# A change to a kernel

A Trainium2 kernel in Tile. Each change is traced through the code before it is run; then its result is given, and at the end why.

## The inputs

From the reference program:

~~~python
D_MODEL = 1024
BATCH = 1
SEQ = 256
DEPTH = 1
HEAD_DIM = 64
MOBA_HEADS = 8
NSA_HEADS = 8
NSA_GROUPS = 2
NSA_HPG = NSA_HEADS // NSA_GROUPS
N_HEADS_TOTAL = MOBA_HEADS + NSA_HEADS
MOBA_WIDTH = MOBA_HEADS * HEAD_DIM
NSA_WIDTH = NSA_HEADS * HEAD_DIM
NSA_KV_WIDTH = NSA_GROUPS * HEAD_DIM
MOBA_BLOCK = 256
MOBA_TOPK = 3
CMP_LEN = 32
CMP_STRIDE = 16
CMP_HIDDEN = 256
SEL_BLOCK = 64
SEL_TOPN = 16
WINDOW = 512
NUM_BUCKETS = 32
MAX_DISTANCE = 1024
Q_CHUNK = 64
EPS = 1e-6
NEG = -1e30
BIG = 1e30
SPLIT_SIZES = (MOBA_WIDTH, MOBA_WIDTH, MOBA_WIDTH, MOBA_WIDTH, NSA_WIDTH, NSA_KV_WIDTH, NSA_KV_WIDTH, NSA_KV_WIDTH, NSA_KV_WIDTH, NSA_KV_WIDTH, NSA_KV_WIDTH, 3 * NSA_HEADS, NSA_WIDTH, 2 * D_MODEL)
IN_WIDTH = sum(SPLIT_SIZES)
DEPTH_2 = 2
GRID_W = 64
CTX_LEN = 256
N_Q_HEADS = 8
N_KV_HEADS = 2
ATTN_WIDTH = N_Q_HEADS * HEAD_DIM
KV_WIDTH = 2 * N_KV_HEADS * HEAD_DIM
CONV_CH = D_MODEL - ATTN_WIDTH
CONF_K = 31
ROPE_AXIS_DIM = HEAD_DIM // 2
Q_BLOCK = 128
def setup_inputs(seed=0):
    out = dict(first_inputs(seed))
    for name, value in second_inputs(seed + 1).items():
        if name != "x":
            out[name + "_2"] = value
    for name, value in third_inputs(seed + 2).items():
        if name != "x":
            out[name + "_3"] = value
    return out
def setup_inputs(seed=0):
    import zlib
    import numpy as np
    out = dict(_drawn_inputs(seed))
    spreads = {}
    factors = {'q_norm_a': 2.928,
     'k_norm_a': 3.3,
     'q_norm_b': 4.051,
     'k_norm_cmp': 5.12,
     'k_norm_sel': 4.935,
     'k_norm_win': 4.574,
     'cmp_pos_k': 5.923,
     'cmp_pos_v': 2.68,
     'ev_q_g_2': 8.0,
     'ev_k_g_2': 8.0,
     'ev_ln_b_2': 4.265,
     'mem_norm_3': 8.0,
     'gla_gate_b_3': 3.329,
     'gla_out_norm_3': 13.427,
     'mem_qk_norm_3': 8.0,
     'conv_b_3': 2.91}
    for name, (base, spread) in spreads.items():
        noise = np.random.default_rng([zlib.crc32(name.encode()), seed]).standard_normal(out[name].shape)
        drawn = base * np.exp(spread * noise) if base else spread * noise
        out[name] = jnp.asarray(drawn.astype(out[name].dtype))
    for name, factor in factors.items():
        out[name] = (out[name] * factor).astype(out[name].dtype)
    return out
~~~

## The kernel

This version passes the check below. Parts that the changes do not touch are left out, as marked.

~~~python
import math
from contextlib import ExitStack
import numpy as np
import concourse.bass as bass
import concourse.tile as tile
from concourse import mybir
F32 = mybir.dt.float32
F32R = mybir.dt.float32r
I32 = mybir.dt.int32
U32 = mybir.dt.uint32
AF = mybir.ActivationFunctionType
OP = mybir.AluOpType
AX = mybir.AxisListType
PSUM = bass.MemoryType.PSUM
S, D, EPS, NEG = 256, 1024, 1e-6, -1e30
# ... lines 16 to 57 left out
    off, at = {}, 0
# ... lines 59 to 84 left out
        self.at, self.n, self.parts = {}, 0, []
# ... lines 86 to 88 left out
        self.at[name] = (self.n, a.shape[1], a.shape[0])
# ... lines 90 to 93 left out
        for (at, w, r), a in zip(self.at.values(), self.parts):
# ... lines 95 to 106 left out
def _tables(i):
    p = np.arange(128)
    c0 = Cols()
    c0.add("ident", np.eye(128))
# ... lines 111 to 161 left out
    row = np.repeat(np.arange(256 // 64), 64)
    col = np.tile(np.arange(64), 256 // 64)
    inv = 10000.0 ** (-np.arange(0, 32, 2, dtype=np.float32) / 32)
    ang = np.concatenate([row[:, None] * inv, col[:, None] * inv], 1).astype(np.float32)
# ... lines 166 to 185 left out
    same = (p[:, None] // 64) == (p[None, :] // 64)
# ... lines 187 to 191 left out
PS_BUFS = {"acc": 3, "o": 1, "gen": 3}
def PACE(n):
    return 0 if n < 2 else 2
class Parts:
    def __init__(self, pool, tag, dt, per=2):
        self.pool, self.tag, self.dt, self.per, self.tiles = pool, tag, dt, per, {}
# ... lines 198 to 201 left out
    def __getitem__(self, at):
        return self.part(at[1] // self.per)[(slice(None), at[1] % self.per) + tuple(at[2:])]
# ... lines 204 to 208 left out
class Kern:
    def __init__(self, tc, ctx, a, tabs):
        self.tc, self.nc, self.ctx, self.a, self.tabs = tc, tc.nc, ctx, a, tabs
        self.base = ctx.enter_context(tc.tile_pool(name="base", bufs=1))
        self.sm = ctx.enter_context(tc.tile_pool(name="small", bufs=2))
# ... lines 214 to 217 left out
        self.gens, self.gturn = [(self.ps, PS_BUFS["gen"])], 0
# ... lines 219 to 221 left out
        self.x = self.base.tile([128, 2, D], F32, name="x")
        for i in range(2):
            self.nc.sync.dma_start(self.x[:, i], a["x"][128 * i:128 * i + 128])
        self.ident, self.flip = self.t("ident"), self.t("flip")
        self.ones = self.base.tile([128, 128], F32, name="ones")
        self.nc.vector.memset(self.ones, 1.0)
# ... lines 228 to 231 left out
        for k, (at, w, r) in self.tabs[name].at.items():
# ... lines 233 to 241 left out
    def gen(self, name="gen"):
        at = self.gturn % sum(c for _, c in self.gens)
        self.gturn += 1
        for pool, c in self.gens:
            if at < c:
                return pool.tile([128, 512], F32, tag="gen", name=name, bufs=c)
            at -= c
    def small(self, n, name, dt=F32, p=128):
        return self.sm.tile([p, n], dt, name=name)
    def slab(self, n):
        at = self.turn % sum(c for _, c in self.rings)
# ... lines 253 to 261 left out
    def newton(self, x, n, pool=None):
        v = self.nc.vector
        h, y, q, p, i = ((pool or self.sm).tile([128, n], I32 if c == "i" else F32, name=f"rs_{c}{n}") for c in "hyqpi")
# ... lines 265 to 276 left out
    def rsqrt(self, ss, n, dim, pool=None):
        x = (pool or self.sm).tile([128, n], F32, name=f"rs_x{n}")
        self.nc.vector.tensor_scalar(x, ss, 1.0 / dim, EPS, op0=OP.mult, op1=OP.add)
        return self.newton(x, n, pool)
    def across(self, col, pool, name):
        n = col.shape[-1]
        if pool is None:
            d = self.sm.tile([128, 512], F32, tag="sq", name=name, bufs=1)[:, :128 * n].rearrange("p (n s) -> p n s", n=n)
        else:
            d = pool.tile([128, n, 128], F32, name=name, bufs=1)
        self.nc.vector.tensor_tensor(d, self.ident[:, None, :].to_broadcast([128, n, 128]),
                                     col[:, :, None].to_broadcast([128, n, 128]), op=OP.mult)
        p = self.gen(name)
        self.nc.tensor.matmul(p[:, :128 * n], self.ones, d.rearrange("p n s -> p (n s)"), start=True, stop=True)
        return p[:, :128 * n]
    def split(self, hi, lo, src, scale=1.0, eng=None):
        if scale == 1.0:
            self.nc.scalar.copy(hi, src)
            (eng or self.nc.vector).tensor_tensor(lo, src, hi.bitcast(F32), op=OP.subtract)
        else:
            self.nc.scalar.activation(hi, src, AF.Copy, scale=scale)
            self.nc.vector.scalar_tensor_tensor(lo, src, scale, hi.bitcast(F32), op0=OP.mult, op1=OP.subtract)
    def weights(self, key, g, chunks=None, by=None):
        for at, k0, nk, width in (OFF[key][g] if chunks is None else [OFF[key][g][c] for c in chunks]):
# ... lines 301 to 305 left out
            if by is not None:
                self.nc.gpsimd.tensor_tensor(w, w, by[:, None, :].to_broadcast([128, nk, width]), op=OP.mult)
# ... lines 308 to 317 left out
    def mm3(self, out, lh, ll, rh, rl, first, last):
# ... lines 319 to 321 left out
        mm(out, lh, rl, start=False, stop=last)
    def rows(self, key, g, xs, nkt, evac, ps=None, chunks=None, by=None):
# ... lines 324 to 327 left out
        for k0, nk, width, wh, wl in self.weights(key, g, chunks, by):
            for i, p in enumerate(ps):
                ts = slice(128 * i, 128 * i + 128)
# ... lines 331 to 336 left out
    def columns(self, key, g, xs, nkt, evac, m=128):
# ... lines 338 to 340 left out
        for k0, nk, width, wh, wl in self.weights(key, g):
            for i, p in enumerate(ps):
                for k in range(nk):
                    kt = k0 + k
                    c = slice(i * m, i * m + m)
# ... lines 346 to 348 left out
    def residual(self, key, xs, nkt, mrow=None, pool=None, hook=None, gain=None):
        nc = self.nc
        ns = self.norm_state(gain=gain, fp=pool)
        def evac(g):
            def f(i, p):
                c = slice(512 * g, 512 * g + 512)
# ... lines 355 to 362 left out
        if nch == 2:
            ps = self.four(key)
            ps = [ps[:2], ps[2:]]
            for c in range(2):
                for g in range(2):
                    by = None if mrow is None else mrow[:, 512 * g:512 * g + 512]
# ... lines 369 to 377 left out
    def norm_state(self, pool=None, tag="xl", gain=None, fp=None):
        ns = {"ss": self.sm.tile([128, 2, 2], F32, name="ss"), "at": (pool, tag), "gain": gain, "fp": fp, "xh": None}
# ... lines 380 to 382 left out
    def norm_half(self, ns, x, g):
# ... lines 384 to 389 left out
        ps = [self.gen("nt") for _ in range(2)]
        for t in range(2):
            j = self.sm.tile([128, 512], F32, tag="sq", name="sq", bufs=1)
            nc.scalar.activation(j, x[t][:, 512 * g:512 * g + 512], AF.Square, scale=1.0 / 32, accum_out=ns["ss"][:, t, g:g + 1])
            for k in range(4):
                c = 512 * g + 128 * k
                nc.tensor.transpose(ps[k // 2][:, k % 2 * S + 128 * t:k % 2 * S + 128 * t + 128], x[t][:, c:c + 128], self.ident)
        for i, p in enumerate(ps):
            k = 4 * g + 2 * i
            if ns["gain"] is None:
# ... lines 400 to 402 left out
                else:
                    nc.scalar.copy(ns["xt"].part(k // 2), src)
            else:
                f = ns["fp"].tile([128, 2, S], F32, tag="nf", name="nf", bufs=2)
                nc.scalar.activation(f[:, 0], p[:, :S], AF.Copy, scale=ns["gain"][:, k:k + 1])
# ... lines 408 to 433 left out
    def head_rstd(self, x, heads, dim, pool):
        n = 2 * heads
        sq = pool.tile([128, 2, heads * dim], F32, tag="hsq", name="hsq", bufs=1)
        self.nc.scalar.activation(sq, x, AF.Square)
        ss = self.small(n, f"hss{n}")
        self.nc.vector.tensor_reduce(ss.rearrange("p (t h) -> p t h", t=2), sq.rearrange("p t (h d) -> p t h d", d=dim),
                                     axis=AX.X, op=OP.add)
        return self.rsqrt(ss, n, dim).rearrange("p (t h) -> p t h", t=2)
    def scale_heads(self, out, x, r, dim):
        self.nc.vector.tensor_tensor(
            out.rearrange("p t (h d) -> p t h d", d=dim), x.rearrange("p t (h d) -> p t h d", d=dim),
            r[:, :, :, None].to_broadcast(list(r.shape) + [dim]), op=OP.mult)
    def turn_rows(self, out, rows, ncol, scale=None, flip=False):
        nc = self.nc
        for c in range(0, ncol, 2):
            m = min(2, ncol - c)
            p = self.gen("tr")
            for j in range(m):
                for t in range(2):
# ... lines 453 to 455 left out
                    else:
                        nc.tensor.transpose(o, r, self.ident)
            src = p[:, :m * S].rearrange("p (c s) -> p c s", s=S)
            if scale is None:
                nc.scalar.copy(out[:, c:c + m], src)
            else:
                nc.vector.tensor_scalar(out[:, c:c + m], src, scale, None, op0=OP.mult)
    def causal_probs(self, pool, q, k, bias):
        nc = self.nc
        p = [self.gen("sc") for _ in range(2)]
# ... lines 466 to 470 left out
        for i in range(2):
# ... lines 472 to 475 left out
            for j, (c, b) in enumerate(((slice(0, 128), bias[i][:, 128:]), (slice(128, 384), bias[i]))):
                nc.vector.tensor_tensor_reduce(out=l[:, c], in0=p[i][:, c], in1=b, scale=-1.0, scalar=3e38, op0=OP.add,
                                               op1=OP.min, accum_out=m[:, j:j + 1])
                nc.scalar.activation(e[:, c], l[:, c], AF.Exp, bias=m[:, j:j + 1], scale=-1.0, accum_out=s[:, j:j + 1])
            res.append((e, s))
        return res
    def turn_probs(self, pool, e):
        nc = self.nc
        p = self.gen("pt")
# ... lines 485 to 487 left out
        nc.scalar.copy(pt, p[:, :384])
        return pt
    def full_attention(self, pool, o, q, kk, v, nk):
# ... lines 491 to 493 left out
        hs = [slice(0, 64), slice(64, 128)]
        for tt in range(2):
            p = [self.gen("fsc") for _ in range(2)]
            for h in range(2):
                nc.tensor.matmul(p[h][:, :w], q[hs[h], 128 * tt:128 * tt + 128], kk[hs[h]], start=True, stop=True)
            for h in range(2):
# ... lines 500 to 506 left out
                q2 = self.gen("fpt")
                for i in range(nk):
                    nc.tensor.transpose(q2[:, 128 * i:128 * i + 128], e[:, 128 * i:128 * i + 128], self.ident)
                nc.scalar.copy(pt[h][:, :, 128 * tt:128 * tt + 128], q2[:, :w].rearrange("p (i s) -> p i s", i=nk))
        for i in range(nk):
            for h in range(2):
                nc.tensor.matmul(o[hs[h]], v(i, h), pt[h][:, i], start=i == 0, stop=i == nk - 1, tile_position=(0, 64 * h))
    def toeplitz(self, out, rel, line, nh, masked):
        nc = self.nc
        p = self.gen("line")
        nc.tensor.matmul(p[:nh, :384], rel, line, start=True, stop=True)
        with self.tc.tile_pool(name="toep", bufs=1) as pool:
# ... lines 519 to 526 left out
def block1(k):
# ... lines 528 to 531 left out
    with ExitStack() as cx:
        pl = cx.enter_context(tc.tile_pool(name="b1", bufs=1))
        at = cx.enter_context(tc.tile_pool(name="b1at", bufs=2))
        k.load_table("t1", pl)
        t = k.t
        with tc.tile_pool(name="b1n", bufs=1) as np_:
# ... lines 538 to 541 left out
        ea = ey.enter_context(tc.tile_pool(name="b1ea", bufs=1))
# ... lines 543 to 556 left out
        def row_group(g, out):
            def evac(i, p):
                nc.scalar.copy(out[:, i, :p.shape[-1]], p)
# ... lines 560 to 569 left out
        def compress():
# ... lines 571 to 574 left out
            for i, pos in enumerate(("pos_k", "pos_v")):
                p = [k.gen("kd"), k.gen("kd")]
# ... lines 577 to 580 left out
                pk = k.gen("kd")
                for g in range(2):
                    for tt in range(2):
                        nc.tensor.transpose(pk[:, 256 * g + 128 * tt:256 * g + 128 * tt + 128],
                                            dup[:, tt, g].rearrange("p r d -> p (r d)"), k.ident)
                nc.scalar.copy(kd[:, i, :, :256], pk.rearrange("p (g s) -> p g s", g=2))
                for par in range(2):
                    ps_ = slice(64 * par, 64 * par + 64)
                    for g in range(2):
                        v = kd[ps_, i, g, par:]
                        src = bass.AP(tensor=v.tensor, offset=v.offset, ap=[v.ap[0], [2, 16], [16, 16]])
                        nc.vector.tensor_tensor(wn[ps_, i, :, g, :], src,
                                                t(pos)[ps_, :, None].to_broadcast([64, 16, 16]), op=OP.add)
            for half in range(2):
                for i, nm in enumerate(("cmp_w1_k", "cmp_w1_v")):
# ... lines 596 to 598 left out
                    for l in range(8):
                        lp = 8 * half + l
                        nc.tensor.matmul(hid[32 * i:32 * i + 32, :256], wn[:, i, lp].rearrange("p g c -> p (g c)"),
                                         w[:, 256 * l:256 * l + 256], start=lp == 0, stop=lp == 15,
                                         tile_position=(0, 32 * i))
            h = ea.tile([64, 256], F32, name="cmp_x")
            nc.scalar.copy(h, hid[:64, :256])
# ... lines 606 to 612 left out
            p = k.gen("cmp_t")
            for f in range(2):
                nc.tensor.transpose(p[:, 64 * f:64 * f + 64], z[:, 128 * f:128 * f + 128], k.ident[:64, :64])
            ht = ea.tile([128, 2, 64], F32, name="cmp_ht")
            nc.scalar.activation(ht, p[:, :128].rearrange("p (f s) -> p f s", f=2), AF.Copy, scale=0.5)
            p = k.gen("cmp_o")
            for i, nm in enumerate(("w2_k", "w2_v")):
                for f in range(2):
                    nc.tensor.matmul(p[32 * i:32 * i + 32, :64], ht[:, f, 32 * i:32 * i + 32],
                                     t(nm)[:, 64 * f:64 * f + 64], start=f == 0, stop=f == 1, tile_position=(0, 32 * i))
# ... lines 623 to 625 left out
            sq = ea.tile([32, 64], F32, name="cmp_sq")
            nc.scalar.activation(sq, kv[:32], AF.Square, accum_out=ss)
# ... lines 628 to 634 left out
            p = k.gen("cmp_k")
            nc.tensor.transpose(p[:, :32], kn.rearrange("p g d -> p (g d)"), k.ident[:32, :32])
            kc = pl.tile([128, 32], F32, name="cmp_kc")
            nc.vector.tensor_scalar(kc, p[:, :32], t("k_norm_cmp"), None, op0=OP.mult)
            p = k.gen("cmp_v")
            nc.tensor.matmul(p[:, :64], t("cmp_rep"), kv, start=True, stop=True)
            vc = pl.tile([128, 8, 64], F32, name="cmp_vc")
            nc.vector.tensor_tensor(vc, p[:, None, :64].to_broadcast([128, 8, 64]),
                                    t("cmp_vmask")[:, :, None].to_broadcast([128, 8, 64]), op=OP.mult)
            cm["k"], cm["v"] = kc, vc
        def cmp_probs():
            p = k.gen("cmp_s")
# ... lines 647 to 651 left out
            nc.vector.tensor_tensor(l, p[:, :256].rearrange("p (t h c) -> p t h c", t=2, h=8),
                                    t("cmp_add").rearrange("p (t c) -> p t c", t=2)[:, :, None, :].to_broadcast([128, 2, 8, 16]),
# ... lines 654 to 657 left out
            nc.vector.tensor_tensor(lf, lf, m[:, :, None].to_broadcast([128, 16, 16]), op=OP.subtract)
# ... lines 659 to 666 left out
            nc.vector.tensor_tensor(ef, ef, r[:, :, None].to_broadcast([128, 16, 16]), op=OP.mult)
            nc.vector.tensor_tensor(e, e, t("cmp_mul").rearrange("p (t c) -> p t c", t=2)[:, :, None, :].to_broadcast([128, 2, 8, 16]),
                                    op=OP.mult)
            p = k.gen("cmp_pt")
# ... lines 671 to 674 left out
            nc.scalar.copy(pt, p[:, :256])
# ... lines 676 to 691 left out
        def pv(o, v, c, pts, first, last):
            for kt in range(2):
                for h in range(2):
                    ps_, tp = slice(64 * h, 64 * h + 64), (0, 64 * h)
                    if kt == 0:
                        nc.tensor.matmul(o[ps_, :S], v[:, 0, c[h]:c[h] + 64], pts[h][:, :256], start=first, stop=False,
                                         tile_position=tp)
                    else:
                        nc.tensor.matmul(o[ps_, 128:S], v[:, 1, c[h]:c[h] + 64], pts[h][:, 256:], start=False, stop=last,
                                         tile_position=tp)
        halves = (slice(0, 64), slice(64, 128))
# ... lines 703 to 715 left out
        def z_group(g):
            def evac(i, p):
                u = at.tile([128, S], F32, tag="zt", name="zt")
                nc.scalar.activation(u, p, AF.Tanh, scale=0.5)
                nc.vector.scalar_tensor_tensor(uz[:, 2 * g + i], u, 1.0, p, op0=OP.add, op1=OP.mult)
            k.columns("w_in_b", g, xs, 8, evac)
        def gm_group(g):
            def evac(i, p):
                nc.scalar.activation(th[:, g - 4, i], p, AF.Tanh, scale=0.5)
# ... lines 725 to 732 left out
        p = k.gen("gate")
        for tt in range(2):
            nc.tensor.matmul(p[:, 24 * tt:24 * tt + 24], t("flip"), g5[:, tt, 256:280], start=True, stop=True)
        nc.scalar.activation(gate, p[:, :48].rearrange("p (t b h) -> p t b h", t=2, b=3), AF.Tanh, scale=0.5)
# ... lines 737 to 759 left out
            moba(g)
        for g in range(4, 8):
            gm_group(4 + g)
        br, xh, xl = {}, k.high(), k.low()
        for g in range(2):
            def evac_a(i, p):
                m = at.tile([128, S], F32, tag="ma", name="ma", bufs=4)
                nc.vector.scalar_tensor_tensor(m, th[:, 4 * g + i, 0], 1.0, p, op0=OP.add, op1=OP.mult)
                br[i] = m
            def evac_b(i, p):
                m = at.tile([128, S], F32, tag="mb", name="mb")
                nc.vector.scalar_tensor_tensor(m, th[:, 4 * g + i, 1], 1.0, p, op0=OP.add, op1=OP.mult)
                nc.vector.tensor_tensor(m, m, br[i], op=OP.add)
                k.split(xh[:, 4 * g + i], xl[:, 4 * g + i], m, 0.5)
            k.columns("br_a", g, (yh[:, 0:4], yl), 4, evac_a)
            k.columns("br_b", g, (yh[:, 4:8], Later(yl, 4)), 4, evac_b)
        k.step(99)
        return k.residual("out1", (xh, xl), 8)
class Ada:
    def __init__(self, k, pool):
        self.k, self.pool = k, pool
        nc, t, pl = k.nc, k.t, k.base
        k.load_table("ta")
        cc = t("cc")
        s = pl.tile([128, 16], F32, name="ada_s")
        self.st = pl.tile([128, 8, 32], F32, name="ada_st")
        nc.gpsimd.memset(self.st, 0.0)
        nc.scalar.activation(s, cc, AF.Tanh, scale=0.5)
        nc.vector.scalar_tensor_tensor(s, s, 1.0, cc, op0=OP.add, op1=OP.mult)
        nc.vector.tensor_scalar(self.st[:, :, 0:2], s.rearrange("p (k v) -> p k v", v=2), 0.5, None, op0=OP.mult)
        self.mc = [pl.tile([128, 6, 8, 2], F32, name=f"ada_m{l}") for l in range(2)]
    def steps(self):
        k, nc = self.k, self.k.nc
        for l in range(2):
            for j in range(3):
                p = self.pool.tile([128, 512], F32, tag="ada", name="ada")
                for kt in range(8):
                    w = k.slab(2048)
                    nc.sync.dma_start(w, k.a["ada_w_2"][l, 128 * kt:128 * kt + 128, 2048 * j:2048 * j + 2048])
                    for c in range(4):
                        nc.tensor.matmul(p[32 * c:32 * c + 32], self.st[:, kt], w[:, 512 * c:512 * c + 512],
                                         start=kt == 0, stop=kt == 7, tile_position=(0, 32 * c))
                    if kt == 7:
                        self.finish(l, j, p)
                    yield 1
    def finish(self, l, j, p):
        k, nc = self.k, self.k.nc
        ms = k.sm.tile([128, 512], F32, tag="sq", name="ada_ms", bufs=1)
        nc.scalar.copy(ms, p)
        q = k.gen("ada_t")
        for i in range(4):
            nc.tensor.transpose(q[:, 128 * i:128 * i + 128], ms[:, 128 * i:128 * i + 128], k.ident)
        qv = q.rearrange("p (i c) -> p i c", i=4)
        b = k.t(f"ada_b{l}").rearrange("p (m k) -> p m k", m=6)
        for c in range(4):
            m, h = 2 * j + c // 2, slice(4 * (c % 2), 4 * (c % 2) + 4)
            nc.vector.tensor_tensor(self.mc[l][:, m, h, :], qv[:, :, 32 * c:32 * c + 2],
                                    b[:, m, h, None].to_broadcast([128, 4, 2]), op=OP.add)
    def gains(self, l, norm, first, who=0):
        k, nc = self.k, self.k.nc
        g = k.base.tile([128, 2, 8], F32, name=f"ada_g{l}{first}{who}")
        nc.vector.scalar_tensor_tensor(g[:, 0], self.mc[l][:, first + 1, :, who], 1.0, k.t(norm), op0=OP.add, op1=OP.mult)
        nc.vector.tensor_copy(g[:, 1], self.mc[l][:, first, :, who])
        return g[:, 0], g[:, 1]
# ... lines 824 to 829 stand in the diff
        pl = cx.enter_context(tc.tile_pool(name="b2", bufs=1))
        ring = cx.enter_context(tc.tile_pool(name="ring2", bufs=RING_B))
        k.rings.append((ring, RING_B))
        k.load_table("t2", pl)
        more = cx.enter_context(tc.tile_pool(name="more", bufs=MORE))
        for l in range(2):
            if l == 0:
                ns, route = even_mixer(k, ada, ns, pl, more)
            else:
                ns, route = short_conv(k, ada, ns, pl, srow, last)
            srow, last = moe(k, ada, l, ns, route, pl, more)
            ns = k.norm_state()
            if l == 0:
                for g in range(2):
                    k.norm_half(ns, k.x, g)
        k.rings.pop()
        return ns
class Cut:
    def __init__(self, room, bufs=1, **most):
        self.room, self.bufs, self.most, self.tags = [list(r) for r in room], bufs, most, {}
    def tile(self, shape, dt=F32, tag=None, name=None, bufs=None):
        n = math.prod(shape[1:])
        at = self.tags.setdefault(tag or name, [[], 0])
        while len(at[0]) < (bufs or self.bufs):
            m = self.most.get(tag or name, n)
            r = next(r for r in self.room if 2048 - r[1] >= m)
            at[0].append((r[0], r[1]))
            r[1] += m
        at[1] += 1
        w, c = at[0][at[1] % len(at[0])]
        a = w[:, c:c + n]
        names = [f"d{i}" for i in range(len(shape) - 1)]
        return a.rearrange(f"p ({' '.join(names)}) -> p {' '.join(names)}", **dict(zip(names, shape[1:]))) if len(names) > 1 else a
def even_mixer(k, ada, ns, bp, more):
    nc, tc, t = k.nc, k.tc, k.t
    with ExitStack() as cx:
        pl = cx.enter_context(tc.tile_pool(name="ev", bufs=1))
        k.load_table("te", pl)
        w = [more.tile([128, 2048], F32, tag="more", name="ev_w") for _ in range(7)]
        kp = Cut([(w[0], 0)])
        kt_, v, qt = kp.tile([128, 512], name="kt"), kp.tile([128, 4, 128], name="v"), kp.tile([128, 4, S], name="qt")
        gpool = Cut([(w[1], 0)], 2)
        gp = gpool.tile([128, 4, S + 32], name="gp", bufs=1)
        shs = [Cut([(w[2 + i], 0)]).tile([128, 4, S + 28], name="sh") for i in range(2)]
        dgp = Cut([(w[4], 0)], 2)
        cp = Cut([(w[1], 1664), (w[2], 1152), (w[3], 0), (w[5], 0), (w[6], 0)], hsq=1024)
        atp = Cut([(w[5], 0), (w[6], 0)], 2)
        yh = pl.tile([128, 8, S], F32R, name="ev_yh")
        nc.gpsimd.memset(gp[:, :, 0:15], 0.0)
        nc.gpsimd.memset(gp[:, :, S + 15:], 0.0)
        cv = pl.tile([128, 4, S], F32, name="ev_cv")
        mrow = bp.tile([128, D], F32, tag="mrow", name="ev_mrow")
        cw = t("ev_cw").rearrange("p (c k) -> p c k", k=8)
        def gated(g):
            box = []
            def evac(i, p):
                if i == 0:
                    box.append(p)
                    return
                h = gpool.tile([128, S], name="evh")
                nc.scalar.activation(h, p, AF.Tanh, scale=0.5)
                nc.vector.scalar_tensor_tensor(gp[:, g, 15:15 + S], h, 1.0, box[0], op0=OP.add, op1=OP.mult)
            k.columns("ev_ug", g, xs, 8, evac)
            d = tc.dram_tile([128, S + 32], F32, name=f"evd{g}")
# ... lines 894 to 900 left out
        def diagonals(g):
            dg = dgs[g] = dgp.tile([128, 4, 8, 32], name="dg")
            for c in range(4):
                nc.gpsimd.tensor_tensor(dg[:, c], t("ev_half")[:, None, :].to_broadcast([128, 8, 32]),
                                        cw[:, 4 * g + c, :, None].to_broadcast([128, 8, 32]), op=OP.mult)
        def convolve(g, sh):
            dg = dgs[g]
            p = k.acc("ev_conv")
            for j in range(8):
                for c in range(4):
                    nc.tensor.matmul(p[32 * c:32 * c + 32, :S], dg[:, c, j], sh[:, c, 4 * j:4 * j + S], start=j == 0, stop=j == 7,
                                     tile_position=(0, 32 * c))
# ... lines 913 to 919 left out
        xs = k.norm_columns(ns, *ada.gains(0, "norm10", 0), None, cp)
        ada.row(0, 2, mrow)
        ctxr = [cp.tile([128, D], F32, tag=z, name="ctxr") for z in ("evn", "evo")]
# ... lines 923 to 926 left out
        k.rows("ev_kv", 0, xs, 8, lambda i, p: nc.scalar.copy(kvr[:, i], p))
        k.rows("ev_q", 0, xs, 8, lambda i, p: nc.scalar.copy(qr[:, i], p))
        sh = gated(0)
        route = Route(k, ada, 0, bp)
# ... lines 931 to 933 left out
        cs = k.norm_columns(cs, *ada.gains(0, "norm10", 0, 1), yh, cp)
        kvc = cp.tile([128, 2, 256], F32, name="kvc")
        k.rows("ev_kv", 0, cs, 8, lambda i, p: nc.scalar.copy(kvc[:, i], p))
# ... lines 937 to 944 left out
        for rows, nh, gain, sc, out in ((kvr[:, :, :128], 2, "ev_kg", 1.0, kt_[:, None, 256:]), (qr, 8, "ev_qg", 0.125, qt)):
# ... lines 946 to 950 left out
            for i, (f, h) in enumerate(((cos, 0), (sin, 1), (cos, 1), (sin, 0))):
                gb = t(gain)[:, None, 32 * h:32 * h + 32].to_broadcast([128, 2, 32])
# ... lines 953 to 956 left out
            for half in range(2):
                x1, x2 = (nv[:, :, :, 32 * h:32 * h + 32] for h in (half, 1 - half))
                oh = o[:, :, :, 32 * half:32 * half + 32]
                b1, b2 = (tb[:, 2 * half + i, :, None, :].to_broadcast([128, 2, nh, 32]) for i in (0, 1))
# ... lines 961 to 964 left out
        at = cx.enter_context(tc.tile_pool(name="evat", bufs=2))
# ... lines 966 to 979 left out
        for g in range(4):
            nc.tensor.matmul(mean[:, :S], k.ones, cv[:, g], start=g == 0, stop=g == 3)
        mu = at.tile([128, S], F32, tag="ndiag2", name="ev_mu", bufs=1)
        nc.scalar.activation(mu, mean[:, :S], AF.Copy, scale=1.0 / 512)
        sq = [at.tile([128, 2, S], F32, tag="nf", name="ev_sq") for _ in range(2)]
        for g in range(4):
            nc.vector.tensor_tensor(cv[:, g], cv[:, g], mu, op=OP.subtract)
            nc.scalar.activation(sq[g // 2][:, g % 2], cv[:, g], AF.Square)
        var = k.acc("ev_var")
        for tt in range(2):
            for g in range(4):
                nc.tensor.matmul(var[:, tt:tt + 1], sq[g // 2][:, g % 2, 128 * tt:128 * tt + 128], k.ones[:, 0:1], start=g == 0, stop=g == 3)
        rs = k.across(k.rsqrt(var[:, 0:2], 2, 512), at, "ndiag2")
        for g in range(4):
# ... lines 994 to 997 left out
            nc.scalar.activation(h, y, AF.Tanh, scale=0.5)
            nc.vector.scalar_tensor_tensor(y, h, 1.0, y, op0=OP.add, op1=OP.mult)
            k.split(yh[:, 4 + g], yl[:, 4 + g], y, 0.5)
        return k.residual("ev_out", (yh, yl), 8, mrow, at, route.half), route
def short_conv(k, ada, ns, bp, mrow, last):
    nc, tc, t = k.nc, k.tc, k.t
    with ExitStack() as cx:
        pl = cx.enter_context(tc.tile_pool(name="sc", bufs=1))
        at = cx.enter_context(tc.tile_pool(name="scat", bufs=3))
        xs = k.norm_columns(ns, *ada.gains(1, "norm11", 0), None, at)
        with tc.issue_after(last.ins):
            route = Route(k, ada, 1, bp)
# ... lines 1010 to 1013 left out
        for g in range(12):
            def evac(i, p):
                kind, ch = (2 * g + i) % 3, (2 * g + i) // 3
                if kind == 0:
                    st["c"] = at.tile([128, S], F32, tag="scc", name="scc")
                    nc.scalar.copy(st["c"], p)
# ... lines 1020 to 1033 left out
        return k.residual("sc_out", (yh, yl), 8, mrow, at, route.half), route
class Route:
    def __init__(self, k, ada, l, pool):
        nc = k.nc
        self.k, self.p = k, None
        self.g2 = ada.gains(l, f"norm2{l}", 3)
        wr = k.t(f"w_r{l}").rearrange("p (k e) -> p k e", e=16)
        self.wg = pool.tile([128, 2, 8, 16], F32, tag="wg", name="wg")
        for i in range(2):
            nc.vector.tensor_tensor(self.wg[:, i], wr, self.g2[i][:, :, None].to_broadcast([128, 8, 16]), op=OP.mult)
        p = k.gen("rshift")
        for kt in range(8):
            nc.tensor.matmul(p[:, :16], k.ones, self.wg[:, 1, kt], start=kt == 0, stop=kt == 7)
        self.shift = pool.tile([128, 16], F32, tag="rsh", name="rsh")
        nc.vector.tensor_copy(self.shift, p[:, :16])
    def half(self, ns, g):
        if g == 0:
            self.p = self.k.gen("router")
# ... lines 1052 to 1055 left out
def moe(k, ada, l, ns, route, bp, more):
    nc, tc, t, a = k.nc, k.tc, k.t, k.a
    with ExitStack() as cx:
        pl = cx.enter_context(tc.tile_pool(name="moe", bufs=1))
        xst = [None] * 4
        gcol = pl.tile([128, 16], F32, name="gcol")
        icol = pl.tile([128, 16], F32, name="icol")
        srow = bp.tile([128, D], F32, tag="mrow", name="sc_mrow") if l == 0 else None
# ... lines 1064 to 1066 left out
        mo = lambda: [more.tile([128, 2048], F32, tag="more", name="more")]
# ... lines 1068 to 1082 left out
        def part(out, name, e, h, lhs):
            w = place(a[name][l, e, 256 * h:256 * h + 256].rearrange("(k p) f -> p k f", p=128))
            for kk in range(2):
                kt = 2 * h + kk
                for c in range(4):
                    nc.tensor.matmul(out[32 * c:32 * c + 32], lhs(kt), w(kk, c), start=kt == 0, stop=kt == 7, tile_position=(0, 32 * c))
# ... lines 1089 to 1092 left out
        with tc.tile_pool(name="route", bufs=1) as rp:
# ... lines 1094 to 1098 left out
                nc.vector.scalar_tensor_tensor(pv[:, i], pv[:, i], rstd[:, i:i + 1], route.shift, op0=OP.mult, op1=OP.add)
            m, s = k.small(2, "rm"), k.small(2, "rsum")
            nc.vector.tensor_reduce(m, pv, axis=AX.X, op=OP.max, negate=True)
            af = rp.tile([128, 2, 16], F32, name="af")
            for i in range(2):
                nc.scalar.activation(af[:, i], pv[:, i], AF.Exp, bias=m[:, i:i + 1], accum_out=s[:, i:i + 1])
            r = k.small(2, "rrec")
            nc.vector.reciprocal(r, s)
            nc.vector.tensor_tensor(af, af, r[:, :, None].to_broadcast([128, 2, 16]), op=OP.mult)
            p = k.gen("acol")
            for i in range(2):
                nc.tensor.transpose(p[:16, 128 * i:128 * i + 128], af[:, i], k.ident)
            w = p[:16, :S]
            bd = rp.tile([16, 16, 32], F32R, name="bd")
            ones16 = rp.tile([16, 128], F32R, name="ones16")
            nc.vector.tensor_copy(ones16, k.ones[:16])
            gi = rp.tile([16, 2, 32], F32, name="gi")
            iu = rp.tile([16, 32], U32, name="iu")
            for i in range(4):
                c = slice(8 * i, 8 * i + 8)
                nc.vector.max(gi[:, 0, c], w)
                nc.vector.max_index(iu[:, c], gi[:, 0, c], w)
                eng = nc.gpsimd if i < 3 else nc.vector
                eng.tensor_copy(gi[:, 1, c], iu[:, c])
                eng.tensor_tensor(bd[:, :, c], gi[:, 1, None, c].to_broadcast([16, 16, 8]),
                                        t("eye16")[:, :, None].to_broadcast([16, 16, 8]), op=OP.mult)
                if i < 3:
                    w2 = rp.tile([16, S], F32, tag="topw", name="topw", bufs=2)
                    nc.vector.match_replace(w2, gi[:, 0, c], w, -1.0)
                    w = w2
            p = k.gen("irow")
            nc.tensor.matmul(p, ones16, bd.rearrange("p a b -> p (a b)"), start=True, stop=True)
            oh = rp.tile([128, 2, 512], F32R, name="oh")
            for i in range(2):
                nc.vector.tensor_scalar(oh[:, i], p, t("iota_col")[:, i:i + 1], None, op0=OP.is_equal)
            rep = rp.tile([16, 2, 4, 32], F32, name="rep")
            nc.vector.tensor_copy(rep, gi[:, :, None, :].to_broadcast([16, 2, 4, 32]))
            p = k.gen("gcol")
            for i in range(2):
                nc.tensor.transpose(p[:, 16 * i:16 * i + 16], rep[:, i].rearrange("p a b -> p (a b)"), k.ident[:16, :16])
            nc.vector.tensor_copy(gcol, p[:, 0:16])
            nc.vector.tensor_copy(icol, p[:, 16:32])
            xr = []
            for j in range(4):
                c = slice(256 * j, 256 * j + 256)
                f = rp.tile([128, 2, 256], F32, tag="xf", name="xf", bufs=2)
                xr.append(pl.tile([128, 2, 2, 256], F32R, tag=f"xst{j}", name="xr"))
                for i in range(2):
                    nc.scalar.activation(f[:, i], k.x[:, i, c], AF.Copy, scale=rstd[:, i:i + 1])
                nc.scalar.copy(xr[j][:, 0], f)
                nc.gpsimd.tensor_tensor(xr[j][:, 1], f, xr[j][:, 0].bitcast(F32), op=OP.subtract)
            gu = k.gen("gu")
            for j in range(5):
                if j < 4:
                    if j % 2 == 0:
                        four = k.four("gather")
                    ps = four[j % 2 * 2:j % 2 * 2 + 2]
                    for kk, p in enumerate(ps):
                        for i in range(2):
                            for hl in range(2):
                                nc.tensor.matmul(p, xr[j][:, hl, i, 128 * kk:128 * kk + 128], oh[:, i], start=i + hl == 0, stop=i + hl == 2)
                    xst[j] = pl.tile([128, 2, 512], F32, tag=f"xst{j}", name="xst")
                    k0 = 2 * j
                    nc.vector.tensor_scalar(xst[j][:, 0], ps[0], g2[0][:, k0:k0 + 1], g2[1][:, k0:k0 + 1], op0=OP.mult, op1=OP.add)
                    nc.scalar.activation(xst[j][:, 1], ps[1], AF.Identity, scale=g2[0][:, k0 + 1:k0 + 2], bias=g2[1][:, k0 + 1:k0 + 2])
# ... lines 1164 to 1177 stand in the diff
            if e > 0:
                gu = k.gen("gu")
                product(gu[:, 0:256], "moe_w_gate_2", e, chosen(e))
            product(gu[:, 256:], "moe_w_up_2", e, chosen(e))
            hd = wk.tile([128, 256], F32, name="hd")
            nc.scalar.activation(hd, gu[:, 0:256], AF.Tanh, scale=0.5)
            nc.vector.scalar_tensor_tensor(hd, hd, 1.0, gu[:, 0:256], op0=OP.add, op1=OP.mult)
            last = nc.vector.scalar_tensor_tensor(hd, hd, 0.5, gu[:, 256:], op0=OP.mult, op1=OP.mult)
            p = k.gen("hdt")
            for i in range(2):
                nc.tensor.transpose(p[:, 128 * i:128 * i + 128], hd[:, 128 * i:128 * i + 128], k.ident)
            ht = wk.tile([128, 256], F32, name="ht")
            nc.scalar.copy(ht, p[:, :256])
            ohs = wk.tile([128, S], F32, name="ohs")
# ... lines 1192 to 1210 stand in the diff
    g = pool.tile([128, D], F32, name="fin_g")
    src = k.a["final_g_2"]
    nc.scalar.dma_start(g, bass.AP(tensor=src.tensor, offset=src.offset, ap=[[0, 128], [1, D]]))
    n2 = k.norm_state(gain=gain, fp=pool)
    for h in range(2):
        c = slice(512 * h, 512 * h + 512)
        for i in range(2):
            j = pool.tile([128, 512], F32, tag="fsq", name="fsq")
            nc.scalar.activation(j, k.x[:, i, c], AF.Square, scale=1.0 / 32, accum_out=ns["ss"][:, i, h:h + 1])
            nc.vector.tensor_tensor(k.x[:, i, c], k.x[:, i, c], g[:, c], op=OP.mult)
        k.norm_half(n2, k.x, h)
    r1 = k.base.tile([128, 2], F32, name="fin_r1")
    r2 = k.base.tile([128, 2], F32, name="fin_r2")
    nc.vector.tensor_copy(r1, k.norm_rstd(ns))
    v = k.small(2, "fin_v")
    nc.vector.tensor_tensor(v, n2["ss"][:, :, 0], n2["ss"][:, :, 1], op=OP.add)
    nc.vector.tensor_tensor(v, v, r1, op=OP.mult)
    nc.vector.tensor_tensor(v, v, r1, op=OP.mult)
    nc.vector.tensor_scalar(v, v, EPS, None, op0=OP.add)
    nc.vector.tensor_tensor(r2, k.newton(v, 2), r1, op=OP.mult)
    return n2, r1, r2
class Memory:
    def __init__(self, pool):
        self.kt = [pool.tile([128, 2, S], F32, name=f"mem_kt{l}") for l in range(2)]
        self.v = [pool.tile([128, 2, 256], F32, name=f"mem_v{l}") for l in range(2)]
def memory(k, l, mem, mp):
    nc, t = k.nc, k.t
    rows = mp.tile([128, 2, D], F32, name="memr")
    for i in range(2):
        nc.scalar.dma_start(rows[:, i], k.a["mem"][128 * i:128 * i + 128])
    ns = k.norm_state(mp, "mem_l", t(f"mem_norm{l}"), mp)
    ns["xh"] = mp.tile([128, 8, S], F32R, name="mem_h")
    for g in range(2):
        k.norm_half(ns, rows, g)
    rs = mp.tile([128, 2], F32, name="mem_rs")
    nc.vector.tensor_copy(rs, k.norm_rstd(ns))
    kr = mp.tile([128, 2, 256], F32, name="mem_kr")
    def evac(i, p):
        nc.scalar.activation(kr[:, i], p[:, :256], AF.Copy, scale=rs[:, i:i + 1])
        nc.scalar.activation(mem.v[l][:, i], p[:, 256:], AF.Copy, scale=rs[:, i:i + 1])
    k.rows(f"mkv{l}", 0, (ns["xh"], ns["xl"]), 8, evac)
    r = k.head_rstd(kr, 4, 64, mp)
    kn = mp.tile([128, 2, 256], F32, name="mem_kn")
    k.scale_heads(kn, kr, r, 64)
    k.turn_rows(mem.kt[l], kn, 2, t(f"mem_k{l}"))
def block3(k, ns, mem):
    nc, tc, t = k.nc, k.tc, k.t
    with ExitStack() as cx:
        pl = cx.enter_context(tc.tile_pool(name="b3", bufs=1))
        k.load_table("t3", pl)
        with tc.tile_pool(name="fin", bufs=1) as fp:
            ns, r1, r2 = final_norm(k, ns, t("attn_norm0"), fp)
        for l in range(2):
            with ExitStack() as ly:
                yp = ly.enter_context(tc.tile_pool(name="mixy", bufs=1))
                yh = yp.tile([128, 8, S], F32R, name="yh")
                yl = yp.tile([128, 8, S], F32R, name="yl")
                xs = ns["xh"], ns["xl"]
                if l == 0:
                    diff_mixer(k, xs, r1, r2, mem, yh, yl)
                else:
                    rs = pl.tile([128, 2], F32, name="rs")
                    nc.vector.tensor_copy(rs, k.norm_rstd(ns))
                    gla_mixer(k, xs, rs, mem, yh, yl)
# ... lines 1275 to 1290 left out
def diff_mixer(k, xs, r1, rs, mem, yh, yl):
    nc, tc, t = k.nc, k.tc, k.t
    lam0 = 0.8 - 0.6 * math.exp(-0.3 * 0)
    with ExitStack() as cx:
# ... lines 1295 to 1298 left out
        mq = pl.tile([128, 2, 256], F32, name="dmq")
        oa = pl.tile([128, 2, 768], F32, name="doa")
        raw = [pl.tile([128, 2, 512], F32, name="dqr") for _ in range(1)]
        def rows(g, *outs):
            def evac(i, p):
                for a0, n, dst, d0 in outs:
                    nc.scalar.activation(dst[:, i, d0:d0 + n], p[:, a0:a0 + n], AF.Copy, scale=rs[:, i:i + 1])
# ... lines 1306 to 1309 left out
        with tc.tile_pool(name="memory", bufs=1) as mp:
# ... lines 1311 to 1326 left out
        at = cx.enter_context(tc.tile_pool(name="dfat", bufs=2))
        def heads(src, h0, n):
            r = k.head_rstd(src, 4 * n, 64, at)
            nm = at.tile([128, 2, 512], F32, tag="hsq", name="dn", bufs=1)[:, :, :256 * n]
# ... lines 1331 to 1333 left out
        def attend(h):
            hs = (slice(0, 64), slice(64, 128))
# ... lines 1336 to 1341 left out
            for i, c in enumerate((slice(0, 128), slice(128, 384))):
# ... lines 1343 to 1346 left out
            c = slice(128 * h, 128 * h + 128)
# ... lines 1348 to 1350 left out
            nc.scalar.copy(oa[:, :, c], o[:, :256].rearrange("p (t d) -> p t d", t=2))
        def finish(h0, n):
            c = slice(128 * h0, 128 * (h0 + n))
# ... lines 1354 to 1361 left out
        rows(1, (0, 256, v, 0), (256, 256, mq, 0))
# ... lines 1363 to 1377 left out
        cross_attention(k, 0, mem, mq, yh, yl, at)
        attend(5)
        finish(4, 2)
def gla_mixer(k, xs, rs, mem, yh, yl):
    nc, tc, t = k.nc, k.tc, k.t
    with ExitStack() as cx:
        pl = cx.enter_context(tc.tile_pool(name="gl", bufs=1))
        mq = pl.tile([128, 2, 272], F32, name="gmq")
# ... lines 1386 to 1389 left out
        k.rows("gla_a", 3, xs, 8, lambda i, p: nc.scalar.activation(mq[:, i], p, AF.Copy, scale=rs[:, i:i + 1]))
        rr = pl.tile([128, S], F32, name="grr")
        with tc.tile_pool(name="glg", bufs=1) as gp:
            nc.scalar.copy(rr, k.across(rs, gp, "ndiag"))
            p = k.gen("glt")
            for i in range(2):
                nc.tensor.transpose(p[:16, 128 * i:128 * i + 128], mq[:, i, 256:272], k.ident)
# ... lines 1397 to 1400 left out
            for h in range(4):
                p = k.gen("gz")
# ... lines 1403 to 1406 left out
            nc.scalar.activation(b, b, AF.Exp, scale=-1.0)
# ... lines 1408 to 1420 left out
        nc.scalar.activation(ieg, g, AF.Exp, scale=-1.0)
# ... lines 1422 to 1426 left out
        nc.vector.tensor_tensor(kdv, gv_[:, :, 63:64].to_broadcast([96, 16, 64]), gv_, op=OP.subtract)
# ... lines 1428 to 1435 left out
        with tc.tile_pool(name="glr", bufs=2) as rp:
            def evac(g):
                def f(i, p):
                    for c in range(0, 512, 256):
                        n = 512 * g + c
                        dst = v[:, i, n:n + 256] if n < 768 else u[:, i, n - 768:n - 512]
                        nc.scalar.activation(dst, p[:, c:c + 256], AF.Copy, scale=rs[:, i:i + 1])
                        if n >= 768:
                            h = rp.tile([128, 256], F32, tag="gth", name="gth")
                            nc.scalar.activation(h, dst, AF.Tanh, scale=0.5)
# ... lines 1446 to 1449 left out
        at = cx.enter_context(tc.tile_pool(name="glat", bufs=2))
        st = [pl.tile([96, 4, 192], F32, name=f"gst{n}") for n in range(1, 4)]
        for n in range(3):
            tt, hf = n // 2, n % 2
            if hf == 0:
                kdr = at.tile([128, 4, 96], F32, name="kdr", bufs=1)
                p = k.gen("kdt")
                for h in range(4):
                    nc.tensor.transpose(p[:, 96 * h:96 * h + 96], kd[:, h, 128 * tt:128 * tt + 128], k.ident[:96, :96])
                nc.scalar.copy(kdr, p[:, :384].rearrange("p (h d) -> p h d", h=4))
            ps_ = slice(64 * hf, 64 * hf + 64)
            for hp in range(2):
                p = k.gen("kv")
                for h in range(2):
                    nc.tensor.matmul(p[:96, 192 * h:192 * h + 192], kdr[ps_, 2 * hp + h],
                                     v[ps_, tt, 192 * (2 * hp + h):192 * (2 * hp + h) + 192], start=True, stop=True)
# ... lines 1466 to 1474 left out
        for tt in range(2):
            ts = slice(128 * tt, 128 * tt + 128)
            for hp in range(2):
                po = k.bank("o", "go")
                for h in (2 * hp, 2 * hp + 1):
                    p = k.gen("ga")
# ... lines 1481 to 1487 left out
                    for hf in range(2):
                        n = 2 * tt + hf
                        ps_ = slice(64 * hf, 64 * hf + 64)
                        nc.tensor.matmul(o[ps_], sT[:, ps_], v[:, tt, 192 * h:192 * h + 192], start=True, stop=n == 0,
                                         tile_position=(0, 64 * hf))
                        if n:
                            nc.tensor.matmul(o[ps_], qe[:, h, 64 * n:64 * n + 64], st[n - 1][:, h],
                                             start=False, stop=True, tile_position=(0, 64 * hf))
                nc.scalar.copy(oa[:, tt, 384 * hp:384 * hp + 384], po[:, :384])
        cross_attention(k, 1, mem, mq[:, :, :256], yh, yl, at)
# ... lines 1498 to 1506 left out
def conv_ffn(k, l, ns, mem):
    nc, tc, t = k.nc, k.tc, k.t
    with ExitStack() as cx:
        pl = cx.enter_context(tc.tile_pool(name="ff", bufs=1))
        at = cx.enter_context(tc.tile_pool(name="ffat", bufs=2))
# ... lines 1512 to 1516 left out
        for g in range(22):
            st = []
            def evac(i, p):
                ch = g + 22 * i
                y = at.tile([128, S], F32, tag=f"ffc{i}", name="ffc")
                nc.scalar.activation(y, p, AF.Identity, scale=cw[:, ch, 2:3], bias=cb[:, ch:ch + 1])
# ... lines 1523 to 1525 left out
                if i == 1:
                    h = at.tile([128, S], F32, name="ffh")
                    nc.scalar.activation(h, y, AF.Tanh, scale=0.5)
# ... lines 1529 to 1533 left out
        if l == 0:
            with tc.tile_pool(name="memory", bufs=1) as mp:
                memory(k, 1, mem, mp)
        return ns
def build(tc, a, out, tabs):
    with ExitStack() as cx:
        k = Kern(tc, cx, a, tabs)
        with tc.tile_pool(name="adaps", bufs=1, space=PSUM) as ap:
            ada = Ada(k, ap)
            k.fill = ada.steps()
            ns = block1(k)
        k.gens.append((cx.enter_context(tc.tile_pool(name="psum2", bufs=1, space=PSUM)), 1))
        ns = block2(k, ada, ns)
# ... lines 1547 to 1549 left out
def kernel(**inputs):
# ... lines 1551 to 1563 left out
    out = nc.dram_tensor("out", (S, D), F32, kind="ExternalOutput").ap()
# ... lines 1565 to 1567 left out
    return r.results[0]["out"].reshape(1, S, D)
~~~

## The check

Each version is built for the chip and then run in the instruction-level simulator with its race detector on. The run must end, and the outputs must be finite and agree with the reference within bounds. A version can fail by a data race, a semaphore race, a deadlock, NaN or inf, wrong values, a read of memory that it has not written, or a refusal by the build. The simulator fills memory that was never written with NaN and refuses most reads of bytes that still belong to an earlier tile. Tile gives a tile its slot at its first write; tiles of one tag take their slots in the order in which the code first writes them, while other ready work may be reordered; a deadlock over slots is found when the kernel is built.

## Change 1, to the kernel above

~~~diff
--- before.py
+++ after.py
@@ -824,6 +824,17 @@
     def row(self, l, m, out):
         for h in range(2):
             self.k.nc.scalar.copy(out[:, 512 * h:512 * h + 512], self.k.across(self.mc[l][:, m, 4 * h:4 * h + 4, 0], None, "mdiag"))
+    def quarters(self, l, m, out):
+        k, nc = self.k, self.k.nc
+        p = k.gen("quarters")
+        for h in range(2):
+            d = k.sm.tile([128, 512], F32, tag="sq", name="qdiag", bufs=1)
+            nc.vector.tensor_tensor(d.rearrange("p (n s) -> p n s", n=4), k.ident[:, None, :].to_broadcast([128, 4, 128]),
+                                    self.mc[l][:, m, 4 * h:4 * h + 4, 0:1].to_broadcast([128, 4, 128]), op=OP.mult)
+            for c in (2 * h, 2 * h + 1):
+                nc.tensor.matmul(p[32 * c:32 * c + 32, :256], k.ones[:, :32], d[:, c % 2 * 256:c % 2 * 256 + 256], start=True, stop=True,
+                                 tile_position=(0, 32 * c))
+        nc.scalar.copy(out, p[:, :256])
 def block2(k, ada, ns):
     nc, tc = k.nc, k.tc
     with ExitStack() as cx:
@@ -1164,14 +1175,13 @@
                 if j > 0:
                     part(gu[:, 0:256], "moe_w_gate_2", 0, j - 1, chosen(0))
         wk = cx.enter_context(tc.tile_pool(name="moew", bufs=2))
-        mrow = wk.tile([128, D], F32, name="moe_mrow", bufs=1)
-        y = wk.tile([128, D], F32, name="ysm", bufs=1)
-        nc.gpsimd.memset(y, 0.0)
+        mq = wk.tile([128, 256], F32, name="moe_mq", bufs=1)
         yacc = k.four("y")
         for e in range(16):
-            if e == 2:
-                with tc.issue_after(last.ins):
-                    ada.row(l, 5, mrow)
+            if e == 0:
+                ada.quarters(l, 5, mq)
+                for i in range(4):
+                    nc.tensor.matmul(yacc[i], k.ident, k.x[:, i // 2, 512 * (i % 2):512 * (i % 2) + 512], start=True, stop=False)
             if e == 3 and l == 0:
                 with tc.issue_after(last.ins):
                     ada.row(1, 2, srow)
@@ -1192,19 +1202,15 @@
             nc.vector.tensor_scalar(ohs, t("iota_row"), icol[:, e:e + 1], None, op0=OP.is_equal)
             dn = k.gen("dn")
             product(dn[:, :256], "moe_w_down_2", e, lambda kt: ht[:, 128 * (kt % 2) + 32 * (kt // 2):128 * (kt % 2) + 32 * (kt // 2) + 32])
-            for c in range(4):
-                ps_ = slice(32 * c, 32 * c + 32)
-                nc.scalar.activation(y[ps_, 256 * c:256 * c + 256], dn[ps_, :256], AF.Copy, scale=gcol[ps_, e:e + 1])
+            y = wk.tile([128, 256], F32, name="ysm")
+            nc.vector.scalar_tensor_tensor(y, dn[:, :256], gcol[:, e:e + 1], mq, op0=OP.mult, op1=OP.mult)
             for i in range(2):
-                for h in range(2):
-                    nc.tensor.matmul(yacc[2 * i + h], ohs[:, 128 * i:128 * i + 128], y[:, 512 * h:512 * h + 512],
-                                     start=e == 0, stop=e == 15)
-        for i in range(2):
-            for h in range(2):
-                c = slice(512 * h, 512 * h + 512)
-                m = k.sm.tile([128, 512], F32, tag="sq", name="ym", bufs=1)
-                nc.vector.tensor_tensor(m, yacc[2 * i + h], mrow[:, c], op=OP.mult)
-                nc.vector.tensor_tensor(k.x[:, i, c], k.x[:, i, c], m, op=OP.add)
+                for c in (0, 2, 1, 3):
+                    ps_ = slice(32 * c, 32 * c + 32)
+                    nc.tensor.matmul(yacc[2 * i + c // 2][:, c % 2 * 256:c % 2 * 256 + 256], ohs[ps_, 128 * i:128 * i + 128], y[ps_],
+                                     start=False, stop=e == 15, tile_position=(32 * c, 0))
+        for i in range(4):
+            nc.vector.tensor_copy(k.x[:, i // 2, 512 * (i % 2):512 * (i % 2) + 512], yacc[i])
         return srow, last
 def final_norm(k, ns, gain, pool):
     nc = k.nc
~~~

### Trace

1. The hunks in order.
- Hunk 1 adds `Ada.quarters`: one "gen" PSUM tile `p`, two "sq" tiles `d` (bufs=1), four matmuls into `p[32*c:32*c+32, :256]` at tile (0, 32c), and a ScalarE copy into `out`.
- Hunk 2 removes `mrow`, the wide `y` and its memset, and adds `mq` [128, 256]. At e == 0 it calls `quarters(l, 5, mq)` and issues four identity matmuls of `k.x` into `yacc[0..3]` with start=True.
- Hunk 3 replaces four ScalarE copies by one VectorE op into `y` [128, 256] (tag "ysm", bufs=2). It replaces four full-K matmuls by eight K=32 matmuls at tile (32c, 0), in the order c = 0, 2, 1, 3. It replaces the final multiply and add by four copies of `yacc[i]` into `k.x`.

2. What `quarters` computes. `d[p, n, s] = ident[p, s] * mc[l][p, 5, 4h+n, 0]`. The old `row` gave `mrow[128*kk + s] = mc[s, 5, kk, 0]`.
- h=0, c=0: `d[:, 0:256]` covers n = 0, 1, features 0..255, into partitions 0..31.
- h=0, c=1: `d[:, 256:512]`, features 256..511, into partitions 32..63.
- h=1, c=3: `d[:, 256:512]` is kk = 6, 7, features 768..1023, into partitions 96..127.

So `mq[32c+r, j] = mrow[256c+j]`, with all 128 partitions and 256 columns written before the copy. The four writes are column tiles in different quadrants, each with start=True and stop=True, so no group loses its bits. `lhsT` is [128, 32], and the output starts at partition 32c, matching the column position.

3. Is `mc[l][:, 5]` written before the read moved from e == 2 to e == 0? It is written in `finish(l, j=2)` with `m = 2*j + c//2`. `k.fill = ada.steps()` uses the "adaps" pool, which closes when `block1` returns, and `block1` calls `k.step(99)` against 48 yields. The body of `step` is left out, but 99 steps against 48 yields should run them all, so `finish` is likely traced before block2 begins.

4. Slots in `quarters`. The second `d` needs the single "sq" slot. The first `d` is released after matmuls c = 0, 1, which need only a slot for `p`. `p` is first written by those matmuls. At e == 0 the other live "gen" tile is `gu`, whose later writers and readers do not need `mq`. In block2 the ring has 3 + 1 slots over two pools. Turn numbers: `gu` is n, and lines left out between may take turns; then `quarters`, `hdt` and `dn` follow. `p` is released at the ScalarE copy, which waits on nothing later than itself. `dn` of e = 0 is read by the op that needs `mq`, and `mq` does not depend on `dn`. No cycle forms from the printed lines.

5. The seed of `yacc`. `matmul(yacc[i], ident, k.x[...], start=True)` writes [128, 512] fp32, one whole bank on four quadrants: i = 0 is tile 0, columns 0..511, and i = 3 is tile 1, columns 512..1023. The Trainium skill, "PSUM — Partial Sum Buffer", says the first-matmul flag clears the bits and the write sets them on its columns, and it names an identity matmul as the way to seed. Every later matmul has start=False and adds. The repeated stop=True at e == 15 falls on different column halves. The first write of `yacc` moves from the end of e = 0 to its start. The slots come free when the "gather" tiles are evacuated into `xst`, which precedes it in the code. The body of `four` is left out.

6. The new `y`. The inputs are `dn[:, :256]` from PSUM, `gcol[:, e:e+1]` as a pointer scalar and `mq` from SBUF: one PSUM tensor input, all starting at partition 0. `product` is left out; `part` writes `out[32c:32c+32]` for c = 0..3, so all 128 partitions of `dn` hold data. `y[32c+r, j] = dn * gcol * mrow[256c+j]` is fully written on each trip, so the memset has no remaining reader.

7. Values of the scatter. The old `y` was block-diagonal, so the old K=128 product gave, for columns 256c..256c+255, only the contribution of rows 32c..32c+31. The new matmul c contracts `ohs[32c:32c+32, tile i]` with `y[32c:32c+32]` into `yacc[2i + c//2]`, columns `c%2*256`. That is feature block c of token tile i. The gate is applied before the sum instead of after it, which is the same by linearity. The final copy writes x plus the sum. The tile row 32c equals the start partition of both operands, and the output starts at partition 0. The arithmetic agrees with the old version.

8. Banks of the scatter matmuls, for i = 0, in issue order:
- c=0: row tile 0, `yacc[0]`, columns 0..255
- c=2: row tile 64, `yacc[1]`, columns 0..255
- c=1: row tile 32, `yacc[0]`, columns 256..511
- c=3: row tile 96, `yacc[1]`, columns 256..511

For i = 1 the same pattern falls on `yacc[2]` and `yacc[3]`. Each output spans partitions 0..127, all four quadrants. So c=0 and c=1 write one bank, in the same quadrants, from different row tiles; so do c=2 and c=3.

9. Does the interleaving keep them apart? One matmul lies between c=0 and c=1, and it is on a third row tile. The Trainium skill, "TensorE: Matmul & The Clock Gate", says matmuls on distinct row groups run concurrently, starting about 4 ns apart, and that they start and end in program order. In-order start and end do not mean that c=0 ends before c=1 starts. With 256 columns each, c=0 streams for over 100 ns, so c=0, 2, 1, 3 all overlap. The Trainium skill, "PSUM — Partial Sum Buffer", says different row tiles must not access one bank at the same time, that software has to synchronise them, and that two such writes into one bank and quadrant raised the collision error. Disjoint columns do not help, since the unit is bank × quadrant.

10. Does anything order them? All four read the same `ohs` and `y`, which are ready before c=0 starts, so c=1 carries no data wait beyond that of c=0. Tile gives two TensorE instructions queue order only, and that order is not enough across row tiles. The diff adds no manual dependency and no separate PSUM tile per row tile. The printed row-tiled code differs: `full_attention` gives each row half its own tile `p[h]`. The conflict occurs first at l = 0, e = 0, i = 0, between c=0 and c=1, and on every trip after.

11. Remaining places. The removed memset, `mrow` copies and "ym" tiles take only their own waits with them. `last` is still defined for e == 3. The final copies read each bank after its last matmul and write `k.x` after the identity matmuls read it, both tracked by Tile. SBUF use in "moew" falls from 8 KiB to 3 KiB per partition for these tiles.

12. Weighing. Steps 2 to 7 and 11 close on values, initialisation and slots. Steps 8 to 10 leave two TensorE writes from different row tiles into one PSUM bank with nothing between them but queue order, on every schedule. The forecast is a PSUM bank conflict reported as a data race in the first expert's scatter.

Verdict before the run: it fails with a data race (chance of passing: 22 in 100).

### Result

The version failed with a data race.

~~~text
PsumBankConflict: PSUM bank conflict (core 0): PE WRITE(y0_4936) and the earlier PE WRITE(y0_4936) both use PSUM bank 3, partitions 0-31, and nothing orders them: the earlier instruction is PE instruction #2583 and engine PE is only synchronized with PE instructions through #2570. PSUM collision: two Tensor Engine matmuls from different row tiles (stationary operands at SBUF partitions 0 and 32, tiling mode 32x128) write the same PSUM bank quadrant (partitions 0-127 and 0-127) without ordering. The PE array runs different row tiles of one tiling mode concurrently; on trn2 this is NRT error 1004 (PSUM_COLLISION) at 4 or more fp32 columns per matmul and silently wrong sums at 1-2 columns.
Prior Instruction I-5048 :  PE Matmult wait:S[DVE_49]>=711 out=[dt.float32@y0_4936_set:[[512, 128], [1, 256]]] in=[dt.float32@ysm_5046_set:[[256, 32], [1, 256]], dt.float32@ohs_5003_set:[[256, 32], [1, 128]]] start_tensor_calc=False stop_tensor_calc=False tile_size=(32, 128) tile_position=(0, 0) 
Current Instruction I-5050 :  PE Matmult out=[dt.float32@y0_4936_set+256:[[512, 128], [1, 256]]] in=[dt.float32@ysm_5046_set+8192:[[256, 32], [1, 256]], dt.float32@ohs_5003_set+8192:[[256, 32], [1, 128]]] start_tensor_calc=False stop_tensor_calc=False tile_size=(32, 128) tile_position=(32, 0) 
~~~

## Trying a fix

Steps 8 to 10 found this: I-5048 (position (0, 0), #2583) and I-5050 (position (32, 0)) are c=0 and c=1 writing y0_4936 in bank 3. PE is synchronized only through #2570. Each row tile needs its own bank: yacc[c] for feature block c.

~~~diff
--- before.py
+++ after.py
@@ -1181,6 +1181,8 @@
             if e == 0:
                 ada.quarters(l, 5, mq)
-                for i in range(4):
-                    nc.tensor.matmul(yacc[i], k.ident, k.x[:, i // 2, 512 * (i % 2):512 * (i % 2) + 512], start=True, stop=False)
+                for c in range(4):
+                    seed = k.sm.tile([128, 512], F32, tag="sq", name="yseed", bufs=1)
+                    nc.vector.tensor_copy(seed.rearrange("p (i s) -> p i s", i=2), k.x[:, :, 256 * c:256 * c + 256])
+                    nc.tensor.matmul(yacc[c], k.ident, seed, start=True, stop=False)
             if e == 3 and l == 0:
                 with tc.issue_after(last.ins):
@@ -1206,10 +1208,10 @@
             nc.vector.scalar_tensor_tensor(y, dn[:, :256], gcol[:, e:e + 1], mq, op0=OP.mult, op1=OP.mult)
             for i in range(2):
-                for c in (0, 2, 1, 3):
+                for c in range(4):
                     ps_ = slice(32 * c, 32 * c + 32)
-                    nc.tensor.matmul(yacc[2 * i + c // 2][:, c % 2 * 256:c % 2 * 256 + 256], ohs[ps_, 128 * i:128 * i + 128], y[ps_],
+                    nc.tensor.matmul(yacc[c][:, 256 * i:256 * i + 256], ohs[ps_, 128 * i:128 * i + 128], y[ps_],
                                      start=False, stop=e == 15, tile_position=(32 * c, 0))
-        for i in range(4):
-            nc.vector.tensor_copy(k.x[:, i // 2, 512 * (i % 2):512 * (i % 2) + 512], yacc[i])
+        for c in range(4):
+            nc.vector.tensor_copy(k.x[:, :, 256 * c:256 * c + 256], yacc[c].rearrange("p (i s) -> p i s", i=2))
         return srow, last
 def final_norm(k, ns, gain, pool):
~~~

Row tile 32c now writes only yacc[c], with token tile i in columns 256i to 256i+255, so no two row tiles share a bank. One 512-column seed per bank starts both halves, and the final copy uses the same layout. The staging tile reuses the "sq" slot and adds no space. That brings four more tiles to a single slot, each freed by its seed matmul. A slot cycle or a fault hidden behind the first stop is possible but less likely than a pass. Chance of passing: 83 in 100.

The patched version stopped with an error in the simulator.

~~~text
RuntimeError: I-7335: start=False matmul into y0_4936 outside an open accumulation group in that PSUM bank (none started, already stopped, or the data belongs to another group): missing start=True?
~~~

### A second try, on top of the first

The first fault is gone: no bank conflict is reported, and a second fault that the stop had hidden shows. I-7335 is a start=False matmul into y0_4936, which is yacc[0], with no open group in the bank. The seed opens one group over all 512 columns. At e == 15 the scatter runs i = 0 with stop=True on columns 0 to 255 of each yacc[c], which closes the bank's group. The matmul for i = 1, c = 0 is the next one into yacc[0], with start=False, so it finds the group stopped. The line is the change's `stop=e == 15`, which marks both matmuls of a bank; step 5 took the repeated stop as harmless. A repair has to put the stop on the bank's last matmul alone, i = 1 of expert 15. A new start=True would discard the sum.

~~~diff
--- before.py
+++ after.py
@@ -1211,5 +1211,5 @@
                     ps_ = slice(32 * c, 32 * c + 32)
                     nc.tensor.matmul(yacc[c][:, 256 * i:256 * i + 256], ohs[ps_, 128 * i:128 * i + 128], y[ps_],
-                                     start=False, stop=e == 15, tile_position=(32 * c, 0))
+                                     start=False, stop=e == 15 and i == 1, tile_position=(32 * c, 0))
         for c in range(4):
             nc.vector.tensor_copy(k.x[:, :, 256 * c:256 * c + 256], yacc[c].rearrange("p (i s) -> p i s", i=2))
~~~

Each bank now has one start, the seed, then 32 matmuls with start=False, of which only the last, i = 1 at e == 15, stops the group. The final copies come after it. Nothing else moves, so slots and space stay as in the run that got through fifteen experts of the first layer. What remains untested is the final copy layout and the numbers after it; both follow the same column map, so a pass is likely. Chance of passing: 90 in 100.

The patched version passed the check.

The bank layout was run without the single stop in the first try: no bank conflict was reported before the run stopped at I-7335. The single stop was run only on top of that layout, and with it the check passes. The patched version was not run on a chip. It cures the collision for both pairs of row tiles in each token tile, with no added wait between them. The expert sum, `quarters` and the narrow `y` stay. Given up are the direct seed from `k.x`, now staged by four copies that take turns in one "sq" slot, and the interleaved order. The printed lines show no other place to mend.

## Why change 1 failed

The rule that decides the case comes from the Trainium skill, "PSUM — Partial Sum Buffer": different row tiles must not write one bank at the same time, and software has to order them. The old scatter was safe because its matmuls used all 128 rows, one row tile.

The second fault has another rule. In the simulator a stop on one column half of a bank closes the group for the other half too, on the quadrants that the matmul writes, and a later start=False matmul there, outside an open accumulation group, is refused. Here every matmul writes all 128 partitions. Column tiles in different quadrants of one bank are not touched by this: `convolve` and `part` stop them one after another in one bank, and the kernel passes. The same skill page says that the last-matmul flag has no observable effect on hardware. The early stop is therefore a fault against the check, while the collision is one against the chip.

A chip would be harmed by the collision: at 256 columns per matmul, well above 4, the skill page and the message give error 1004 (not run on a chip).

The trace in hindsight. The forecast was right, and by the real cause. Steps 8 to 10 decided it, and they hold. Step 5 noted the repeated stop at e == 15 and passed over it because the column halves differ; the first try kept that stop and met the simulator's rule, which does not tell column halves of a bank apart. Steps 3 to 6 rested partly on left-out lines (`step`, `four`, `product`, the "gen" turns between `gu` and `quarters`). The patched version keeps `quarters` and its call at e == 0, the identity seed in a new layout, and the new `y` line, so its result settles those doubts for the simulator. The second pair of step 8, c = 2 and c = 3, no longer shares a bank either.

To carry over. When a full-K matmul is split into row tiles with `tile_position=(32 * c, 0)`, list the PSUM bank and quadrants that each row tile writes. Two row tiles in one bank and quadrant can collide even on disjoint columns and with another matmul issued between them, unless more than queue order keeps them apart. Then count the start and stop flags per bank and quadrant, not per column half: where one group covers several column ranges, the stop belongs on the last matmul of that group alone.
